# A change to a kernel

A Trainium2 kernel in Tile. Each change is traced through the code before it is run; then its result is given, and at the end why.

## The inputs

From the reference program:

~~~python
D_MODEL = 1024
BATCH = 1
SEQ = 512
DEPTH = 1
N_MEM = 256
HEAD_DIM = 64
NSA_HEADS = 8
NSA_KV_HEADS = 2
NSA_GROUP = NSA_HEADS // NSA_KV_HEADS
NSA_WIDTH = NSA_HEADS * HEAD_DIM
KV_WIDTH = NSA_KV_HEADS * HEAD_DIM
RWKV_HEADS = 8
RWKV_WIDTH = RWKV_HEADS * HEAD_DIM
MIX_WIDTH = NSA_WIDTH + RWKV_WIDTH
CMP_LEN = 32
CMP_STRIDE = 16
CMP_HIDDEN = 256
SEL_BLOCK = 64
SEL_TOP = 16
WINDOW = 512
Q_BLOCK = 128
DECAY_LORA = 64
AAA_LORA = 64
GATE_LORA = 128
N_BUCKETS = 32
MAX_DISTANCE = 2048
XATTN_HEADS = 4
XATTN_HEAD = D_MODEL // XATTN_HEADS
D_FF = -(-(8 * D_MODEL) // (3 * 256)) * 256
RMS_EPS = 1e-6
LNX_EPS = 64e-5
FORCE_SCORE = 1e4
NEG_SCORE = -1e9
NSA_SIZES = (NSA_WIDTH,) + (KV_WIDTH,) * 6 + (NSA_HEADS * 3,)
RWKV_SIZES = (RWKV_WIDTH,) * 3 + (DECAY_LORA, AAA_LORA, GATE_LORA)
NSA_COLS = sum(NSA_SIZES)
RWKV_COLS = sum(RWKV_SIZES)
IN_COLS = NSA_COLS + RWKV_COLS
kernel_name = 'hybrid_nsa_rwkv7_block'
~~~

The reference program's inputs, by name, type and shape:

~~~text
x: float32 [1, 512, 1024]
mem: float32 [1, 256, 1024]
rel_bias: float32 [32, 8]
norm_f_g: float32 [1024]
norm_mix_g: float32 [1, 1024]
w_in: float32 [1, 1024, 3096]
nsa_gate_b: float32 [1, 24]
cmp_pe_k: float32 [1, 32, 64]
cmp_pe_v: float32 [1, 32, 64]
cmp_k_w1: float32 [1, 2048, 256]
cmp_k_b1: float32 [1, 256]
cmp_k_w2: float32 [1, 256, 64]
cmp_v_w1: float32 [1, 2048, 256]
cmp_v_b1: float32 [1, 256]
cmp_v_w2: float32 [1, 256, 64]
rwkv_mu: float32 [1, 1792]
rwkv_w0: float32 [1, 512]
rwkv_w_up: float32 [1, 64, 512]
rwkv_a0: float32 [1, 512]
rwkv_a_up: float32 [1, 64, 512]
rwkv_g_up: float32 [1, 128, 512]
rwkv_k_k: float32 [1, 512]
rwkv_k_a: float32 [1, 512]
rwkv_r_k: float32 [1, 8, 64]
rwkv_lnx_w: float32 [1, 512]
rwkv_lnx_b: float32 [1, 512]
w_out: float32 [1, 1024, 1024]
norm_x_g: float32 [1, 1024]
norm_mem_g: float32 [1, 1024]
w_q_x: float32 [1, 1024, 1024]
w_kv_x: float32 [1, 1024, 2048]
w_o_x: float32 [1, 1024, 1024]
norm_ffn_g: float32 [1, 1024]
w_gate: float32 [1, 1024, 2816]
w_up: float32 [1, 1024, 2816]
w_down: float32 [1, 2816, 1024]
~~~

## The kernel

This version passes the check below. Parts that the changes do not touch are left out, as marked.

~~~python
import math
from contextlib import ExitStack
import numpy as np
import concourse.bass as bass
import concourse.tile as tile
from concourse import mybir
F32 = mybir.dt.float32
F32R = mybir.dt.float32r
AF = mybir.ActivationFunctionType
ALU = mybir.AluOpType
D = 1024
T = 512
NM = 256
DFF = 2816
NF = DFF // 128
KD = D // 128
RW0 = 1304
CW = -0.5 * math.exp(-0.5)
NQ, NT, NU = 26, 10, 4
C_ID, C_TRI, C_BONE, C_CEN, C_MASK, C_VAL = 0, 128, 256, 384, 512, 640
def _constants():
    p = np.arange(128)
    same = (p[:, None] // 64) == (p[None, :] // 64)
    ident = np.eye(128)
    tri = same & (p[:, None] <= p[None, :])
    bone = same * 1.0
    cen = ident - bone / 64.0
    s = p[:, None] % 64
    c = p[None, :]
    mask = np.where(c < 64, s < c, s <= c - 64)
    val = (p[:, None] >= 31) * 1.0
    cst = np.concatenate([ident, tri, bone, cen, mask, val], axis=1).astype(np.float32)
    dist = np.arange(640) - 127
    n = np.maximum(dist, 0)
    nf = np.maximum(n, 1).astype(np.float32)
    large = 16 + (np.log(nf / np.float32(16)) / math.log(2048 / 16) * 16).astype(np.int32)
    bucket = np.where(n < 16, n, np.minimum(large, 31))
    oneh = np.zeros((33, 640), np.float32)
    live = dist >= 0
    oneh[bucket[live], np.arange(640)[live]] = 1.0
    oneh[32, ~live] = 1.0
    return cst, oneh
INV_LAG, CH_LAG = 28.0, 1.4
ADJ, MUL = {}, {}
class Threads:
    def __init__(self, mark, **pools):
        self.clock, self.q, self.ev, self.n, self.mark = 0.0, [], {}, 0, mark
        self.pools = pools
    def add(self, prio, name, gen, at=0.0):
        self.q.append([prio, self.n, max(at, self.clock), None, gen, name, 0])
        self.n += 1
    def done(self, ev, lag=0.0):
        self.ev[ev] = self.clock + lag
    def fits(self, t):
        return t[3] is None or (isinstance(t[3], dict) and all(self.pools[p] >= n for p, n in t[3].items()))
    def free(self, **kw):
        for p, n in kw.items():
            self.pools[p] += n
    def run(self):
        while self.q:
            for t in self.q:
                if isinstance(t[3], str) and t[3] in self.ev:
                    t[2], t[3] = max(t[2], self.ev[t[3]]) + ADJ.get(t[5].split()[0] + ":%d" % t[6], 0.0), None
            live = [t for t in self.q if self.fits(t)]
            assert live, (self.pools, [(t[5], t[6], t[3]) for t in self.q])
            ready = [t for t in live if t[2] <= self.clock]
            if not ready:
                self.clock = min(t[2] for t in live)
                continue
            t = min(ready, key=lambda t: (t[0], t[1]))
            if t[3]:
                for p, n in t[3].items():
                    self.pools[p] -= n
                t[3] = None
            self.mark(t[5] + ":%d" % t[6])
            t[6] += 1
            try:
                y = next(t[4])
            except StopIteration:
                self.q.remove(t)
                continue
            if isinstance(y, (str, dict)):
                t[3] = y
            else:
                t[2] = self.clock + y * MUL.get(t[5].split()[0], 1.0) + ADJ.get(t[5].split()[0] + ":%d" % t[6], 0.0)
def _body(ctx, tc, I, out, dbg=None, upto=99, mark=lambda s: None):
    nc = tc.nc
    V, A, G, PE = nc.vector, nc.scalar, nc.gpsimd, nc.tensor
    ps1 = bass.MemoryType.PSUM
    cp = ctx.enter_context(tc.tile_pool(name="cp", bufs=1))
    pp = ctx.enter_context(tc.tile_pool(name="pp", bufs=1))
    qp = ctx.enter_context(tc.tile_pool(name="qp", bufs=1, space=ps1))
    dp = ctx.enter_context(tc.tile_pool(name="dp", bufs=1, space=bass.MemoryType.DRAM))
    cnt = [0]
    def nm(s):
        cnt[0] += 1
        return f"{s}_{cnt[0]}"
    def mk(tag, bufs):
        def f(shape=(128, 512), dt=F32, n=tag):
            return pp.tile(list(shape), dt, tag=tag, bufs=bufs, name=nm(n))
        return f
    def mkp(tag, bufs, w=512):
        def f(shape=None, n=tag):
            return qp.tile(list(shape or (128, w)), F32, tag=tag, bufs=bufs, name=nm(n))
        return f
    tX = mk("XN", 2)
    tQ = mk("Q", NQ)
    tT = mk("T", NT)
    tU = mk("U", NU)
    tI = mk("WI", 1)
    tW = mk("W", 2)
    tH = mk("WH", 2)
    tL = mk("WL", 2)
    t5 = mk("s512", 5)
    t1 = mk("s1k", 5)
    tS = mk("st", 12)
    pA, pB, pC, pD, pS = mkp("A", 2), mkp("B", 2), mkp("C", 1), mkp("D", 1), mkp("S", 2)
    v32 = lambda t: t.bitcast(F32)
    th = Threads(mark, Q=NQ - 7, T=NT, U=NU)
    def small(shape, n):
        return cp.tile(list(shape), F32, tag=nm(n), name=nm(n))
    def after(ins, first):
        tc.add_manual_dep(ins.ins, first.ins.name,
                          mybir.DependencyInfo(mybir.DependencyClass.NoSync, mybir.DependencyReason.DATA), reason="order")
        return ins
    last = [None]
    def pin(ins, cost):
        if last[0] is not None:
            after(ins, last[0])
        last[0] = ins
        th.clock += cost
        return ins
    def free(ap):
        n = 1
        for d in ap.shape[1:]:
            n *= d
        return n
    def mm(o, l, r, start, stop):
        m, n = free(l), free(r)
        if l.dtype == F32R:
            c = (0.055 if m <= 64 else 0.107) if n <= 128 else n * 0.000422
        elif m <= 32:
            c = 0.04
        elif m <= 64:
            c = max(0.08, n * 0.0009 + 0.02)
        else:
            c = max(0.214, n * 0.00168)
        return pin(PE.matmul(o, lhsT=l, rhs=r, start=start, stop=stop, skip_group_check=True), c)
    def tr(o, i, idn):
        return pin(PE.transpose(o, i, idn), 0.109 if i.shape[0] > 64 else 0.056)
    def D_(name, ap):
        if dbg is not None and name in dbg:
            nc.sync.dma_start(dbg[name], ap)
    def bcast(src, n, off=0, parts=128):
        return bass.AP(tensor=src.tensor, offset=src.offset + off, ap=[[0, parts], [1, n]])
    mark("params")
    def gain(n):
        g = tQ([128, 1024], n="gain")
        return g, A.dma_start(g, bcast(I[n], 1024))
    xt = [tQ([128, 1024], n="x") for _ in range(4)]
    cst = small([128, 641], "cst")
    x_load = lambda i: nc.sync.dma_start(xt[i], I["x"][0, i * 128:(i + 1) * 128, :])
    x_load(0)
    gmix, _ = gain("norm_mix_g")
    x_load(1)
    A.dma_start(cst, I["cst"])
    x_load(2)
    x_load(3)
    ident, tri = cst[:, 0:128], cst[:, 128:256]
    bones, cen, mask2 = cst[:, 256:384], cst[:, 384:512], cst[:, 512:640]
    valid0 = cst[:, 640:641]
    rows = tT([70, 128], n="rows")
    plist = [("rwkv_mu", 14), ("rwkv_k_k", 4), ("rwkv_k_a", 4), ("rwkv_r_k", 4),
             ("rwkv_a0", 4), ("rwkv_lnx_w", 4), ("rwkv_lnx_b", 4),
             ("cmp_pe_k", 16), ("cmp_pe_v", 16)]
    off = {}
    r0 = 0
    for n, k in plist:
        off[n] = r0
        r0 += k
    pcol = small([128, 70], "pcol")
    col = lambda n, k: pcol[:, off[n] + k:off[n] + k + 1]
    omu, oka, ha0, kst = small([128, 14], "omu"), small([128, 4], "oka"), small([128, 4], "ha0"), small([128, 2], "kst")
    bones_r = cp.tile([128, 128], F32R, tag="bones_r", name="bones_r")
    G.memset(kst[:, 0:1], -0.5)
    G.memset(kst[:, 1:2], 64e-5)
    mhalf = kst[:, 0:1]
    def param_loads():
        for n, k in plist:
            a = I[n][0]
            if len(a.shape) == 2:
                a = a.rearrange("a b -> (a b)")
            nc.sync.dma_start(rows[off[n]:off[n] + k, :], a.rearrange("(k p) -> k p", p=128))
        nc.sync.dma_start(aup[64:128, :], I["rwkv_a_up"][0])
        nc.sync.dma_start(wup[0:64, :], I["rwkv_w_up"][0])
        nc.sync.dma_start(wup[64:65, :], I["rwkv_w0"])
        nc.sync.dma_start(gb, bcast(I["nsa_gate_b"], 24))
    def params():
        pt = pB(n="pt")
        tr(pt[:, :70], rows, ident[:70, :70])
        V.tensor_copy(pcol, pt[:, :70])
        V.tensor_scalar(omu, pcol[:, 0:14], -1.0, 1.0, op0=ALU.mult, op1=ALU.add)
        V.tensor_scalar(oka, pcol[:, off["rwkv_k_a"]:off["rwkv_k_a"] + 4], -1.0, 1.0, op0=ALU.mult, op1=ALU.add)
        V.tensor_scalar(ha0, pcol[:, off["rwkv_a0"]:off["rwkv_a0"] + 4], 0.5, None, op0=ALU.mult)
        V.tensor_copy(bones_r, bones)
    def rstd(x):
        sq, ss = [tT(n="sq") for _ in range(2)], tS([128, 2], n="ss")
        A.activation(sq[0], x[:, 0:512], AF.Square, accum_out=ss[:, 0:1])
        V.tensor_tensor_reduce(out=sq[1], in0=x[:, 512:1024], in1=x[:, 512:1024], scale=1.0, scalar=D * 1e-6,
                               op0=ALU.mult, op1=ALU.add, accum_out=ss[:, 1:2])
        V.tensor_scalar(ss[:, 0:1], ss[:, 0:1], ss[:, 1:2], 1.0 / D, op0=ALU.add, op1=ALU.mult)
        G.tensor_tensor(ss[:, 1:2], ss[:, 0:1], mhalf, op=ALU.pow)
        return ss[:, 1:2]
    def scaled(x, g, keep):
        r = rstd(x)
        ys = []
        for h in range(2):
            hs = slice(h * 512, h * 512 + 512)
            y = tT(n="xs") if keep else x[:, hs]
            if h == 0:
                V.scalar_tensor_tensor(y, x[:, hs], r, g[:, hs], op0=ALU.mult, op1=ALU.mult)
            else:
                A.activation(y, x[:, hs], AF.Copy, scale=r)
                G.tensor_tensor(y, y, g[:, hs], op=ALU.mult)
            ys.append(y)
        return ys
    def flip(ys, dst):
        for h in range(2):
            p = pB([128, 4, 128], n="tr")
            for k in range(4):
                tr(p[:, k], ys[h][:, k * 128:(k + 1) * 128], ident)
            for z, (H, L) in enumerate(dst(h)):
                n = H.shape[1]
                split(H, L, p[:, z * n:z * n + n])
            yield 0
    def norm_tile(x, g, dst, keep):
        ys = scaled(x, g, keep)
        th.free(T=2)
        yield 4.0
        yield from flip(ys, dst)
    def split(H, L, src, eng=None):
        A.copy(H, src)
        (eng or V).tensor_sub(L, src, v32(H))
    class Feat:
        def __init__(self, *HL):
            self.HL, self.per = HL, KD // len(HL)
        def h(self, k, sl=slice(None), z=0):
            return self.HL[k // self.per][z][:, k % self.per, sl]
        def l(self, k, sl=slice(None)):
            return self.h(k, sl, 1)
        def dst(self, i):
            sl = slice(i * 128, (i + 1) * 128)
            def f(h):
                if self.per == KD:
                    return [[x[:, h * 4:h * 4 + 4, sl] for x in self.HL[0]]]
                n = len(self.HL) // 2
                return [[x[:, :, sl] for x in p] for p in self.HL[h * n:h * n + n]]
            return f
    def qpair(n):
        t = tQ([128, 2, 512], F32R, n=n)
        return t[:, 0, :], t[:, 1, :]
    def wload(parts, kt, cols, dst=None, eng=None):
        w = tW([128, kt, cols], n="w")
        for sl, c0, s in parts:
            nc.sync.dma_start(w[sl, :, c0:c0 + s.shape[2]], s)
        h, l = dst or (tH([128, kt, cols], F32R, n="wh"), tL([128, kt, cols], F32R, n="wl"))
        split(h, l, w, eng)
        return h, l
    ALLP = slice(0, 128)
    def wcols(name, c0, n, k0=0, k1=KD):
        return I[name][0].rearrange("(k p) c -> p k c", p=128)[:, k0:k1, c0:c0 + n]
    def proj(p, W, xn, sl=slice(0, T)):
        WH, WL = W
        for k in range(KD):
            mm(p[:, sl], WH[:, k, :], xn.h(k, sl), k == 0, False)
            mm(p[:, sl], WH[:, k, :], xn.l(k, sl), False, False)
            mm(p[:, sl], WL[:, k, :], xn.h(k, sl), False, k == KD - 1)
            yield 0
    def bulk(items):
        W = items[0][0]()
        for n, (ld, run, *_) in enumerate(items):
            nxt = None
            if n + 1 < len(items):
                if len(items[n + 1]) > 2:
                    yield items[n + 1][2]
                nxt = items[n + 1][0]()
            yield from run(W)
            W = nxt
    def feat_item(parts, xn, fin, bank=None, need=None):
        def ld():
            return wload(parts, KD, 128)
        def run(W):
            p = (bank or pA)(n="pj")
            yield from proj(p, W, xn())
            if need:
                yield need
            fin(p)
        return ld, run
    def duo(xn, ev, one, two):
        def ld():
            return [wload(one[0], KD, 128), wload(two[0], KD, 128)]
        def run(W):
            p = [one[1](n="pj"), two[1](n="pj")]
            for h in range(2):
                for i in range(2):
                    yield f"{ev}{2 * h + i}"
                for z in range(2):
                    yield from proj(p[z], W[z], xn(), slice(h * 256, h * 256 + 256))
            for z, x in enumerate((one, two)):
                if len(x) > 3:
                    yield x[3]
                x[2](p[z])
# ... lines 313 to 315 left out
    def start():
        ys = [scaled(xt[i], gmix, False) for i in range(4)]
        yield 6.0
        for i in range(4):
            yield from flip(ys[i], xn.dst(i))
            th.done(f"xn{i}", 1.5)
            yield 1.0
        th.free(Q=5)
        params()
    def mix(p, m, o):
        tmp = tT(n="tmp")
        G.memset(tmp[:, 0:1], 0.0)
        A.activation(tmp[:, 1:512], p[:, 0:511], AF.Copy, scale=col("rwkv_mu", m))
        V.scalar_tensor_tensor(o, p, omu[:, m:m + 1], tmp, op0=ALU.mult, op1=ALU.add)
# ... lines 330 to 332 left out
    def lora_fin(p):
        mix(p, 12, wdad)
        G.memset(thd[64:65, :], 1.0)
        A.activation(thd[0:64, :], wdad[0:64, :], AF.Tanh)
        th.done("lora", 3.0)
    def gd_fin(p):
        mix(p, 13, sgd)
        A.activation(sgd, sgd, AF.Tanh, scale=0.5)
        G.tensor_scalar(sgd, sgd, 0.5, 0.5, op0=ALU.mult, op1=ALU.add)
    AR, AM, BKt, VT, rkv = {}, {}, {}, {}, {}
    oT = {}
    WC = small([128, 4, 8], "WC")
    def bsum(x, n, al):
        H, L = al(dt=F32R, n="bh"), al(dt=F32R, n="bl")
        split(H, L, x)
        yield 2.5
        p = pS(n=n)
        mm(p, bones_r, H, True, False)
        mm(p, bones_r, L, False, True)
        yield p
    def rkv_item(j, m):
        def fin(p):
            o = tT(n="rkv")
            mix(p, 4 * m + j, o)
            rkv[j, m] = o
            th.done(f"rkv{j}{m}", 2.0)
        return feat_item([(ALLP, 0, wcols("w_in", RW0 + 512 * m + j * 128, 128))], xn1, fin, need=dict(T=1))
    ndr = dp.tile([128, 32, 32], F32, name="ndr")
    ndv = ndr.rearrange("(h e j c) s t -> h e j s c t", h=2, e=2, j=4, c=8)
    bdr = dp.tile([4, 128, 512], F32, name="bdr")
    def rwkv_pair(j):
# ... lines 364 to 367 left out
        yield dict(T=2)
        p = pS(n="z")
        for i in range(4):
            mm(p[:, i * 128:(i + 1) * 128], thd[:, i * 128:(i + 1) * 128], wup[:, j * 128:(j + 1) * 128], True, True)
        tw = tT(n="thw")
        A.activation(tw, p, AF.Tanh, scale=0.5)
        p = pS(n="za")
        mm(p, aup[64:128, j * 128:(j + 1) * 128], wdad[64:128, :], True, True)
        av = tT(n="a")
# ... lines 377 to 379 left out
        yield 4.0
        p = pS(n="cum")
        for i in range(4):
            mm(p[:, i * 128:(i + 1) * 128], tw[:, i * 128:(i + 1) * 128], tri, True, True)
# ... lines 384 to 438 left out
        for e in range(2):
            am = tQ([128, 8, 128], n="AM")
            sl = slice(e * 64, e * 64 + 64)
            for hf in range(2):
                p = pB(n="sc")
                for c in range(4):
                    cc = hf * 4 + c
# ... lines 446 to 465 left out
        for e in range(2):
            p = pB(n="bkt")
            pv = p.rearrange("p (c d) -> p c d", c=8)
            for c in range(8):
# ... lines 470 to 475 left out
        if j == 0:
            yield dict(Q=2)
        p = pB(n="vt")
        pv = p.rearrange("p (c d) -> p c d", c=8)
        for c in range(8):
# ... lines 481 to 484 left out
        for hf in range(2):
# ... lines 486 to 490 left out
    def inverse():
# ... lines 492 to 503 left out
        ydr = dp.tile([128, 32, 32], F32, name="ydr")
        V.tensor_copy(nb[0:64], yb[0:64].rearrange("p s t -> p t s"))
        xdr = dp.tile([64, 32, 32], F32, name="xdr")
# ... lines 507 to 522 left out
        LT = {}
        for g in range(2):
            LT[g] = tU([128, 16, 32], n="LT")
            p = (pC, pS)[g](n="lt")
            pv = p.rearrange("p (b t) -> p b t", b=16)
            for jj in range(2):
# ... lines 529 to 536 left out
        for g in range(2):
            p = (pC, pS)[g](n="y12")
            pv = p.rearrange("p (b t) -> p b t", b=16)
            for jj in range(2):
# ... lines 541 to 549 left out
            yield 0
        th.add(0, "chain", chain(), th.clock + 1.0)
    HEADS = [(j, e, e * 64) for j in range(4) for e in range(2)]
    def chain():
        yield "vt"
        def own(q):
            p = pS([128, 2, 4, 64], n="zv")
            for c in (2 * q, 2 * q + 1):
                for j, e, o in HEADS:
                    r = slice(64 - o, 128 - o)
                    mm(p[o:o + 64, c % 2, j, :], AM[j][e][r, c, 0:64], VT[c // 4][r, c % 4, j, :], True, True)
            z = tU([128, 2, 4, 64], n="zv")
            A.copy(z, p)
            return z
        zv = own(0)
        yield CH_LAG
        p = pC([128, 2, 4, 64], n="ch")
        S = None
        for c in range(8):
# ... lines 569 to 571 left out
            if c > 0:
                for j, e, o in HEADS:
                    mm(p[o:o + 64, 0, j, :], AR[j][o:o + 64, c, 0:64], S[o:o + 64, j, :], True, True)
                Z = t1([128, 4, 64], n="Z")
                V.tensor_add(Z, p[:, 0], zv[:, c % 2])
                yield CH_LAG
            else:
                Z = zv[:, 0]
# ... lines 580 to 587 left out
            if c < 7:
# ... lines 589 to 591 left out
                if c == 0:
                    V.tensor_copy(Sn, p[:, 0])
                else:
                    G.tensor_tensor(Sn, S, WC[:, :, c:c + 1].broadcast_to([128, 4, 64]), op=ALU.mult)
                    V.tensor_add(Sn, p[:, 0], Sn)
# ... lines 597 to 601 left out
            S = Sn
            yield CH_LAG
        th.done("chain", 1.0)
        th.free(Q=16, U=4)
        yield dict(Q=1)
        gup = tQ([128, 512], n="gup")
        A.dma_start(gup, I["rwkv_g_up"][0])
        for j in range(4):
# ... lines 610 to 626 left out
            yield 6.0
            p = pS(n="g")
            mm(p, gup[:, j * 128:(j + 1) * 128], sgd, True, True)
            V.tensor_mul(rs, p, rs)
# ... lines 631 to 637 left out
    def cv_item(b):
        c0, pe = ((512, "cmp_pe_k"), (640, "cmp_pe_v"))[b]
        def fin(p):
# ... lines 641 to 647 left out
            for g in range(2):
                for par in range(2):
                    sl = slice(par * 64, par * 64 + 64)
                    s = (kv if par == g else kvs)[sl, :]
                    s = bass.AP(tensor=s.tensor, offset=s.offset + par, ap=[list(s.ap[0]), [2, 16], [16, 31]])
                    (V if par == g else G).tensor_tensor(bl[sl, :, g, 0:31], s, pec[sl].broadcast_to([64, 16, 31]), op=ALU.add)
            blks[b] = bl
            th.done(f"blk{b}", 8.0)
            th.free(T=2)
        return feat_item([(ALLP, 0, wcols("w_in", c0, 128))], xn1, fin, need=dict(Q=1, T=2))
    KK = []
    def k_item(br):
        def fin(p):
            if br == 0:
                KK.extend(tQ([128, 2, 512], F32R, n="K") for _ in range(2))
            split(KK[0][:, br, :], KK[1][:, br, :], p)
        return feat_item([(ALLP, 0, wcols("w_in", (768, 1024)[br], 128))], xn1, fin, need=None if br else dict(Q=2))
    Vt = []
    gates, gb = small([128, 4, 24], "gates"), small([128, 24], "gb")
    vacc = []
    def vg_item(k0, k1):
        def ld():
            return wload([(ALLP, 0, wcols("w_in", 896, 128, k0, k1)), (ALLP, 128, wcols("w_in", 1152, 152, k0, k1))], k1 - k0, 280)
        def run(W):
            WH, WL = W
            if k0 == 0:
                vacc.extend([pA(n="vg"), pA(n="vg"), pS(n="vg"), pS(n="vg")])
            for i in range(4):
                sl = slice(i * 128, i * 128 + 128)
# ... lines 677 to 695 left out
    def q_item(jp):
        def fin(p):
            H, L = qpair("q")
            A.activation(H, p, AF.Copy, scale=0.125)
            V.scalar_tensor_tensor(L, p, 0.125, v32(H), op0=ALU.mult, op1=ALU.subtract)
            qT[jp] = (H, L)
            th.done(f"q{jp}", 2.0)
        return feat_item([(ALLP, 0, wcols("w_in", jp * 64, 64)), (ALLP, 64, wcols("w_in", 256 + jp * 64, 64))], xn1, fin, need=dict(Q=1))
    Kc, VcB = [], small([64, 128], "VcB")
    cmph = []
    def cmp_item(q):
        def ld():
            w = tW([128, 2, 2, 256], n="w1")
            for b, n in enumerate(("cmp_k_w1", "cmp_v_w1")):
                nc.sync.dma_start(w[:, b], I[n][0].rearrange("(k p) c -> p k c", p=128)[:, q * 2:q * 2 + 2, :])
            return w
        def run(w):
            if q == 0:
                yield "blk0"
                yield "blk1"
                cmph.append(pD(n="cmph"))
            for k in range(2):
                kt = q * 2 + k
# ... lines 719 to 726 left out
    def compress():
# ... lines 728 to 745 left out
        yield 7.0
        pt = pB(n="ht")
        for k in range(2):
            tr(pt[:, k * 128:k * 128 + 128], hb[:, k * 128:k * 128 + 128], ident)
        hT = tT([128, 2, 128], n="hT")
        A.copy(hT.rearrange("p a b -> p (a b)"), pt[:, 0:256])
        Kc.extend(cp.tile([128, 64], F32R, tag=f"Kc{z}", name=f"Kc{z}") for z in range(2))
# ... lines 753 to 755 left out
        yield 1.0
        pk = pB(n="kc")
        for g in range(2):
            for k in range(2):
# ... lines 760 to 769 left out
    udr = dp.tile([8, 640], F32, name="udr")
    def bias():
# ... lines 772 to 778 left out
        for h in range(2):
            p = pB(n="ub")
            mm(p[0:8, 0:320], rb, oh[:, h * 320:h * 320 + 320], True, True)
            V.tensor_copy(ub[:, h * 320:h * 320 + 320], p[0:8, 0:320])
# ... lines 783 to 785 left out
    def bt_load(jp):
        b = tQ([128, 2, 512], n="Bt")
        for a in range(2):
            s = udr[4 * a + jp:4 * a + jp + 1, :]
            A.dma_start(b[:, a, :], bass.AP(tensor=s.tensor, offset=s.offset, ap=[[1, 128], [1, 512]]))
        BT[jp] = b
    def unit(u):
        jp, i = u // 4, u % 4
        yield dict(T=4 if i < 2 else 6)
        n, ncm = 128 * (i + 1), 8 * i + 7
        qs = slice(i * 128, i * 128 + 128)
        Bt = BT[jp]
        qH, qL = qT[jp]
        KH, KL = KK
        mx, sm = tS([128, 2, 3], n="mx"), tS([128, 2, 3], n="sm")
        pc = t5([128, 64], n="pc")
        G.memset(pc, 0.0)
        pcs = pB(n="pcs")
        mm(pcs[:, 0:64], qH[:, qs], Kc[0], True, False)
        mm(pcs[:, 0:64], qH[:, qs], Kc[1], False, False)
        mm(pcs[:, 0:64], qL[:, qs], Kc[0], False, True)
        for a in range(2):
            cs = slice(a * 32, a * 32 + ncm)
            V.tensor_tensor_reduce(out=pc[:, cs], in0=pcs[:, cs], in1=Bt[:, a, 128 * i + 96::-16], scale=-1.0, scalar=3e38,
                                   op0=ALU.add, op1=ALU.min, accum_out=mx[:, a, 0:1])
            A.activation(pc[:, cs], pc[:, cs], AF.Exp, bias=mx[:, a, 0:1], scale=-1.0, accum_out=sm[:, a, 0:1])
        ST = []
        for a in range(2):
            sl = slice(a * 64, a * 64 + 64)
            if i < 2:
                f = pS(n="ps")[:, 0:2 * n].rearrange("p (a b) -> p a b", a=2)
                regs = [(f, slice(0, 2))]
                f = [f[:, 0], f[:, 1]]
            else:
                f = [pS(n="ps")[:, 0:n] for _ in range(2)]
                regs = [(f[b], slice(b, b + 1)) for b in range(2)]
            for o, bs in regs:
                kh, kl = KH[sl, bs, 0:n], KL[sl, bs, 0:n]
                mm(o, qH[sl, qs], kh, True, False)
                mm(o, qH[sl, qs], kl, False, False)
                mm(o, qL[sl, qs], kh, False, True)
            if i < 2:
                s2 = tT([128, 2, n], n="S")
                s2 = [s2[:, 0], s2[:, 1]]
            else:
                s2 = [tT([128, n], n="S") for _ in range(2)]
            for br in range(2):
                s = s2[br]
                V.tensor_tensor_reduce(out=s, in0=f[br], in1=Bt[:, a, n - 1::-1], scale=-1.0, scalar=3e38,
                                       op0=ALU.add, op1=ALU.min, accum_out=mx[:, a, br + 1:br + 2])
                A.activation(s, s, AF.Exp, bias=mx[:, a, br + 1:br + 2], scale=-1.0,
                             accum_out=sm[:, a, br + 1:br + 2])
                ST.append(s)
            if a == 0 and i >= 2:
                yield 0.5 + 0.0026 * n
        V.reciprocal(sm.rearrange("p a b -> p (a b)"), sm.rearrange("p a b -> p (a b)"))
        gv = gates[:, i, :].rearrange("p (a r) -> p a r", a=2)[:, :, 3 * jp:3 * jp + 3]
        V.tensor_mul(sm, sm, gv)
        if i == 0:
            V.tensor_scalar(sm[:, :, 0], sm[:, :, 0], valid0, None, op0=ALU.mult)
        V.tensor_tensor(pc.rearrange("p (a c) -> p a c", a=2), pc.rearrange("p (a c) -> p a c", a=2),
                        sm[:, :, 0:1].broadcast_to([128, 2, 32]), op=ALU.mult)
        for br in range(2):
            for a in range(2):
                s = ST[a * 2 + br]
                (G if br == 1 and a == 0 else V).tensor_scalar(s, s, sm[:, a, br + 1:br + 2], None, op0=ALU.mult)
        th.done(f"s{u}", 0.5)
        if i == 3:
            th.free(Q=2 if jp < 3 else 4)
        yield 3.0 + 0.004 * n
        if i > 0:
            yield f"pv{jp}"
        else:
            if not oTset[0]:
                oTset[0] = True
            if jp > 0:
                yield f"o{jp - 1}"
            PVb[jp] = pD(n="pv")
        pv = PVb[jp]
        pt = pB(n="pct")
        tr(pt[0:64, 0:128], pc, ident)
        pcT = t5([64, 128], n="pcT")
        V.tensor_copy(pcT, pt[0:64, 0:128])
        def scores_T(brs):
            r = []
            for a in range(2):
                pt = pB(n="pt")
                m = 0
                for br in brs:
                    for k in range(i + 1):
                        tr(pt[:, m:m + 128], ST[a * 2 + br][:, k * 128:k * 128 + 128], ident)
                        m += 128
                w = tT([128, m], n="PT")
                if a == 0:
                    A.copy(w, pt[:, 0:m])
                else:
                    V.tensor_copy(w, pt[:, 0:m])
                r.append(w)
            return r
        for brs in ([(0, 1)] if i < 2 else [(0,), (1,)]):
            PT = scores_T(brs)
            th.free(T=2)
            yield 0.7 + 0.0012 * n
            if brs[0] == 0:
                mm(pv[:, qs], VcB, pcT, i == 0, False)
                if i == 0:
                    th.done(f"pv{jp}")
            m = 0
            for br in brs:
                for k in range(i + 1):
                    for a in range(2):
                        mm(pv[a * 64:a * 64 + 64, qs], Vt[0][:, k, br * 128 + a * 64:br * 128 + a * 64 + 64],
                           PT[a][:, m:m + 128], False, br == 1 and k == i)
                    m += 128
            if brs[0] == 0 and i >= 2:
                pass
        th.free(T=2)
        th.done(f"u{u}")
        if i == 3:
            if jp == 3:
                th.free(Q=1)
            yield dict(Q=1)
            oT[jp] = qpair("oT")
            split(*oT[jp], pv)
            th.done(f"o{jp}", 1.5)
    def attention():
        yield "Kc"
        for u in range(16):
            if u % 4 == 0:
                yield f"q{u // 4}"
                if u == 0:
                    yield dict(Q=1)
                    bt_load(0)
                if u < 12:
                    yield dict(Q=1)
                    bt_load(u // 4 + 1)
            if u >= 2:
                yield f"u{u - 2}"
            th.add(2, "attention", unit(u), th.clock)
            yield f"s{u}"
    mn, kx, vx, mt, kxt = [], {}, {}, [], [None]
    def mem_load(dep):
        tmp = tX([128, 3, 1024], n="mem")
        gm = tmp[:, 2]
        after(nc.sync.dma_start(gm, bcast(I["norm_mem_g"], 1024)), dep)
        for i in range(2):
            mt.append(tmp[:, i])
            after(nc.sync.dma_start(mt[i], I["mem"][0, i * 128:(i + 1) * 128, :]), dep)
        m2 = tX([128, 2, KD, 256], F32R, n="mn")
        mn.append(Feat([m2[:, 0], m2[:, 1]]))
        for i in range(2):
            yield dict(T=2)
            yield from norm_tile(mt[i], gm, mn[0].dst(i), False)
        kxt[0] = tX([128, KD, 2, 256], F32R, n="kx")
        th.done("mn", 1.5)
    def kx_item(k):
        def ld():
            return wload([(ALLP, 0, wcols("w_kv_x", k * 128, 128))], KD, 128)
        def run(W):
            yield "mn"
            p = pA(n="kx")
            WH, WL = W
            o = p[:, 0:256]
            for d in range(KD):
                h, l = mn[0].h(d), mn[0].l(d)
                mm(o, WH[:, d, :], h, d == 0, False)
                mm(o, WH[:, d, :], l, False, False)
                mm(o, WL[:, d, :], h, False, d == KD - 1)
                yield 0
            kx[k] = (kxt[0][:, k, 0, :], kxt[0][:, k, 1, :])
            split(kx[k][0], kx[k][1], o)
        return ld, run
    vxa = {}
    def vx_item(hf, q):
        def ld():
            return wload([(ALLP, 0, wcols("w_kv_x", 1024 + hf * 512, 512, q * 2, q * 2 + 2))], 2, 512)
        def run(W):
            yield "mn"
            h, w = W
            if q == 0:
                vxa[hf] = [pA(n="vx") for _ in range(2)]
            for k2 in range(2):
                k = q * 2 + k2
                for i in range(2):
                    sl = slice(i * 128, i * 128 + 128)
                    xh, xl = mn[0].h(k, sl), mn[0].l(k, sl)
                    o = vxa[hf][i]
                    mm(o, xh, h[:, k2], k == 0, False)
                    mm(o, xh, w[:, k2], False, False)
                    mm(o, xl, h[:, k2], False, k == KD - 1)
                yield 0
            if q == 3:
                yield dict(Q=2)
                for i in range(2):
                    vx[i, hf] = qpair("vx")
                    split(*vx[i, hf], vxa[hf][i])
        return ld, run
    xr, acc = [], {}
    def wout_item(hf, q):
        cs = slice(hf * 512, hf * 512 + 512)
        wv = I["w_out"][0]
        def ld():
            if q < 2:
                parts = [(slice(a * 64, a * 64 + 64), 0,
                          wv[a * 256 + q * 128:a * 256 + q * 128 + 128, cs].rearrange("(k d) c -> d k c", d=64)) for a in range(2)]
            else:
                parts = [(ALLP, 0, wcols("w_out", hf * 512, 512, q * 2, q * 2 + 2))]
            return wload(parts, 2, 512)
        def run(W):
            h, w = W
            if hf == 0:
                for k2 in range(2):
                    yield f"o{q * 2 + k2}"
            if q == 0:
                acc[hf] = [pA(n="acc"), pA(n="acc"), pS(n="acc"), pS(n="acc")] if hf == 0 else \
                    [pB(n="acc"), pB(n="acc"), pC(n="acc"), pD(n="acc")]
            for k2 in range(2):
                k = q * 2 + k2
                for i in range(4):
                    sl = slice(i * 128, i * 128 + 128)
                    o = acc[hf][i]
                    mm(o, oT[k][0][:, sl], h[:, k2], k == 0, False)
                    mm(o, oT[k][0][:, sl], w[:, k2], False, False)
                    mm(o, oT[k][1][:, sl], h[:, k2], False, k == KD - 1)
                    yield 0
            if q == 3:
                for i in range(4):
                    V.tensor_add(xr[i][:, cs], acc[hf][i], xr[i][:, cs])
                    if hf == 1:
                        D_(f"x1_{i}", xr[i])
                if hf == 1:
                    th.free(Q=8)
                    for i in range(4):
                        th.done(f"x1_{i}", 0.8 * (i + 1))
        return ld, run
    def xr_load(dep):
        for i in range(4):
            xr.append(tQ([128, 1024], n="xr"))
            after(nc.sync.dma_start(xr[i], I["x"][0, i * 128:(i + 1) * 128, :]), dep)
    def norm_all(name, f, g, ev, done):
        name.append(f)
        for i in range(4):
            def one(i=i):
                yield f"{ev}_{i}"
                yield dict(T=4)
                yield from norm_tile(xr[i], g, f.dst(i), True)
                th.free(T=2)
                th.done(f"{done}{i}", 1.5)
            th.add(1, "norm", one(), th.clock)
        th.free(Q=0)
    xn2, xq, ox = [], {}, {}
    def xq_fin(k):
        def fin(p):
            H, L = xq[k] = qpair("xq")
            A.activation(H, p, AF.Copy, scale=1.0 / 16)
            V.scalar_tensor_tensor(L, p, 1.0 / 16, v32(H), op0=ALU.mult, op1=ALU.subtract)
            if k == 1:
                th.free(Q=1)
            if k == 7:
                th.free(Q=8)
            if k % 2 == 1:
                th.add(1, "xatt", xhead(k // 2), th.clock + 2.0)
        return fin
    def xq_part(k):
        return [(ALLP, 0, wcols("w_q_x", k * 128, 128))]
    def xhead(hx):
        P4 = []
        yield dict(T=2)
        for i in range(4):
            sl = slice(i * 128, i * 128 + 128)
            ps = pS(n="xs")[:, 0:256]
            for d in range(2):
                xh, xl = xq[hx * 2 + d]
                kh, kl = kx[hx * 2 + d]
                mm(ps, xh[:, sl], kh, d == 0, False)
                mm(ps, xh[:, sl], kl, False, False)
                mm(ps, xl[:, sl], kh, False, d == 1)
            st = tS([128, 2], n="st")
            V.tensor_reduce(st[:, 0:1], ps, axis=mybir.AxisListType.X, op=ALU.max, negate=True)
            if i % 2 == 0:
                pr2 = tT([128, 2, 256], n="xp")
            pr = pr2[:, i % 2, :]
            A.activation(pr, ps, AF.Exp, bias=st[:, 0:1], accum_out=st[:, 1:2])
            V.reciprocal(st[:, 1:2], st[:, 1:2])
            V.tensor_scalar(pr, pr, st[:, 1:2], None, op0=ALU.mult)
            P4.append(pr)
            if i > 0:
                yield 1.2
        th.free(Q=2)
        yield 2.5
        yield dict(T=4)
        PT = []
        for m in range(2):
            pt = pB(n="xpt")
            for i in range(4):
                tr(pt[:, i * 128:i * 128 + 128], P4[i][:, m * 128:m * 128 + 128], ident)
            H, L = tT(dt=F32R, n="xpH"), tT(dt=F32R, n="xpL")
            split(H, L, pt)
            PT.append((H, L))
        th.free(T=2)
        yield 2.0
        for d in range(2):
            po = pS(n="xo")
            hf, c0 = (hx * 256 + d * 128) // 512, (hx * 256 + d * 128) % 512
            for m in range(2):
                vh, vl = vx[m, hf]
                ph_, pl_ = PT[m]
                cs = slice(c0, c0 + 128)
                mm(po, vh[:, cs], ph_, m == 0, False)
                mm(po, vh[:, cs], pl_, False, False)
                mm(po, vl[:, cs], ph_, False, m == 1)
            if d == 1:
                th.free(T=4)
            yield dict(Q=1)
            ox[hx * 2 + d] = qpair("ox")
            split(*ox[hx * 2 + d], po)
            th.done(f"ox{hx * 2 + d}", 1.8)
            if hx == 3 and d == 1:
                th.free(Q=4)
            yield 0
    wo1 = []
    def wo_item(hf, q):
        cs = slice(hf * 512, hf * 512 + 512)
        def ld():
            if hf == 1:
                dst = tuple(tQ([128, 2, 512], F32R, n="wo") for _ in range(2))
                wo1.append(dst)
            return wload([(ALLP, 0, wcols("w_o_x", hf * 512, 512, q * 2, q * 2 + 2))], 2, 512, dst if hf else None)
        def run(W):
            h, w = W
            if hf == 1 and q < 3:
                return
            if q == 0:
                acc[2] = [pA(n="acc"), pA(n="acc"), pC(n="acc"), pD(n="acc")]
            if hf == 0:
                for k2 in range(2):
                    k = q * 2 + k2
                    yield f"ox{k}"
                    for i in range(4):
                        sl = slice(i * 128, i * 128 + 128)
                        o = acc[2][i]
                        mm(o, ox[k][0][:, sl], h[:, k2], k == 0, False)
                        mm(o, ox[k][0][:, sl], w[:, k2], False, False)
                        mm(o, ox[k][1][:, sl], h[:, k2], False, k == KD - 1)
                        yield 0
                if q == 3:
                    for i in range(4):
                        V.tensor_add(xr[i][:, cs], acc[2][i], xr[i][:, cs])
                return
            for i in range(4):
                sl = slice(i * 128, i * 128 + 128)
                o = (pS if i % 2 else pB)(n="acc")
                for k in range(KD):
                    wh, wl = wo1[k // 2][0][:, k % 2], wo1[k // 2][1][:, k % 2]
                    mm(o, ox[k][0][:, sl], wh, k == 0, False)
                    mm(o, ox[k][0][:, sl], wl, False, False)
                    mm(o, ox[k][1][:, sl], wh, False, k == KD - 1)
                    yield 0
                V.tensor_add(xr[i][:, cs], o, xr[i][:, cs])
                D_(f"x2_{i}", xr[i])
                th.done(f"x2_{i}", 0.8)
            th.free(Q=16)
        return (ld, run, dict(Q=2)) if hf else (ld, run)
    xn3, hid = [], {}
    pgs = {}
    def ffn_part(f, up):
        return [(ALLP, 0, wcols("w_up" if up else "w_gate", f * 128, 128))]
    def gate_fin(f):
        return lambda p: pgs.__setitem__(f, p)
    def up_fin(f):
        def fin(p):
            pg = pgs[f]
            t = tT(n="th")
            A.activation(t, pg, AF.Tanh, scale=0.5)
            V.scalar_tensor_tensor(t, t, 1.0, pg, op0=ALU.add, op1=ALU.mult)
            V.scalar_tensor_tensor(t, t, 0.5, p, op0=ALU.mult, op1=ALU.mult)
            hid[f] = qpair("hid")
            split(*hid[f], t)
            th.done(f"hid{f}", 5.0)
            if f == 0:
                th.free(Q=1)
        return fin
    NR = 4
    wdr, gf = [], []
    def down_item(k):
        def ld():
            src = I["w_down"][0, k * 128:k * 128 + 128, :].rearrange("p (o c) -> p o c", o=1)
            dst = None
            if k >= NF - NR:
                if not wdr:
                    wdr.extend(tX([128, NR, 1024], F32R, n="wdr") for _ in range(2))
                z = k - NF + NR
                dst = (wdr[0][:, z:z + 1], wdr[1][:, z:z + 1])
            return wload([(ALLP, 0, src)], 1, 1024, dst)
        def step(o, k, i, hf, h, w):
            sl, cs = slice(i * 128, i * 128 + 128), slice(hf * 512, hf * 512 + 512)
            mm(o, hid[k][0][:, sl], h[:, cs], k == 0, False)
            mm(o, hid[k][0][:, sl], w[:, cs], False, False)
            mm(o, hid[k][1][:, sl], h[:, cs], False, k == NF - 1)
        def run(W):
            h, w = W
            if k == 0:
                acc[3] = [pA(n="acc"), pA(n="acc"), pB(n="acc"), pB(n="acc"), pS(n="acc"), pS(n="acc"), pC(n="acc"), pD(n="acc")]
                yield "hid20"
            if k < NF - NR:
                for i in range(4):
                    for hf in range(2):
                        step(acc[3][2 * i + hf], k, i, hf, h[:, 0], w[:, 0])
                        yield 0
                th.free(Q=1)
            elif k == NF - 1:
                yield "hid21"
                for i in range(4):
                    for hf in range(2):
                        for z in range(NR):
                            step(acc[3][2 * i + hf], NF - NR + z, i, hf, wdr[0][:, z], wdr[1][:, z])
                            yield 0
                        cs = slice(hf * 512, hf * 512 + 512)
                        V.tensor_add(xr[i][:, cs], acc[3][2 * i + hf], xr[i][:, cs])
                    r = rstd(xr[i])
                    for hf in range(2):
# ... lines 1207 to 1210 left out
    def call(f, need=None):
        def run(W):
            if need:
                yield need
            f()
        return (lambda: None), run
    def wait(ev):
        def run(W):
            yield ev
        return (lambda: None), run
    def spawn_pair(j):
        return call(lambda: th.add(1, f"pair {j}", rwkv_pair(j), th.clock))
    dep = {}
    def note(n):
        return call(lambda: dep.__setitem__(n, last[0]))
    items = [duo(xn1, "xn", ([(ALLP, 0, wcols("w_in", RW0 + 1536, 128))], pA, lora_fin),
                 ([(ALLP, 0, wcols("w_in", RW0 + 1664, 128))], pA, gd_fin))]
    for j in (0, 1):
        items += [spawn_pair(j)] + [rkv_item(j, m) for m in (1, 0, 2)]
# ... lines 1230 to 1240 left out
    items += [call(lambda: th.add(4, "mem", mem_load(last[0]), th.clock))]
    items += [kx_item(k) for k in range(8)] + [wait("chain")] + [vx_item(0, q) for q in range(4)]
    items += [call(lambda: xr_load(last[0]), dict(Q=4))]
    items += [wout_item(hf, q) for hf in range(2) for q in range(4)]
    def x_norm():
        g, i = gain("norm_x_g")
        after(i, last[0])
        f = Feat(*[[tQ([128, 2, T], F32R, n="xn") for _ in range(2)] for _ in range(4)])
        norm_all(xn2, f, g, "x1", "xn2")
    items += [call(x_norm, dict(Q=9))] + [vx_item(1, q) for q in range(4)]
    items += [duo(lambda: xn2[0], "xn2", (xq_part(0), pA, xq_fin(0), dict(Q=1)), (xq_part(1), pA, xq_fin(1), dict(Q=1)))] + \
        [feat_item(xq_part(k), lambda: xn2[0], xq_fin(k), need=dict(Q=1)) for k in range(2, 8)] + [wo_item(0, q) for q in range(4)] + [wo_item(1, q) for q in range(4)]
    def f_norm():
        g, i = gain("norm_ffn_g")
        after(i, last[0])
        f = Feat([tX([128, KD, T], F32R, n="xn") for _ in range(2)])
        norm_all(xn3, f, g, "x2", "xn3")
    k = len(items) - 1
    items.insert(k, call(f_norm, dict(Q=1)))
    def gf_load():
        g, i = gain("norm_f_g")
        after(i, last[0])
        gf.append(g)
    fx = lambda: xn3[0]
    items += [duo(fx, "xn3", (ffn_part(0, 0), pA, gate_fin(0)), (ffn_part(0, 1), pC, up_fin(0), dict(Q=1)))]
    for f in range(1, NF):
        items += [feat_item(ffn_part(f, 0), fx, gate_fin(f)), feat_item(ffn_part(f, 1), fx, up_fin(f), (pC, pD)[f % 2], dict(Q=1))]
    items += [down_item(k) for k in range(2)] + [call(gf_load, dict(Q=1))] + [down_item(k) for k in range(2, NF)]
    def main():
        first = items[0][0]()
        param_loads()
        items[0] = (lambda: first, items[0][1])
        yield 0
        yield from bulk(items)
# ... lines 1275 to 1278 left out
_INS = ['x', 'mem', 'rel_bias', 'norm_f_g', 'norm_mix_g', 'w_in', 'nsa_gate_b', 'cmp_pe_k', 'cmp_pe_v',
# ... lines 1280 to 1284 left out
def kernel(**inputs):
# ... lines 1286 to 1292 left out
    for name, a in given.items():
        arrays[f"in_{name}_dram"] = a
        args[name] = nc.dram_tensor(f"in_{name}_dram", a.shape, mybir.dt.from_np(a.dtype), kind="ExternalInput").ap()
    out = nc.dram_tensor("out_0_dram", (1, T, D), F32, kind="ExternalOutput").ap()
# ... lines 1297 to 1302 left out
~~~

## The check

Each version is built for the chip and then run in the instruction-level simulator with its race detector on. The run must end, and the outputs must be finite and agree with the reference within bounds. A version can fail by a data race, a semaphore race, a deadlock, NaN or inf, wrong values, a read of memory that it has not written, or a refusal by the build. The simulator fills memory that was never written with NaN and refuses most reads of bytes that still belong to an earlier tile. Tile gives a tile its slot at its first write; tiles of one tag take their slots in the order in which the code first writes them, while other ready work may be reordered; a deadlock over slots is found when the kernel is built.

## Change 1, to the kernel above

~~~diff
--- before.py
+++ after.py
@@ -41,7 +41,7 @@
     oneh[32, ~live] = 1.0
     return cst, oneh
 INV_LAG, CH_LAG = 28.0, 1.4
-ADJ, MUL = {}, {}
+ADJ, MUL = {}, {"chain":1.5}
 class Threads:
     def __init__(self, mark, **pools):
         self.clock, self.q, self.ev, self.n, self.mark = 0.0, [], {}, 0, mark
~~~

### Trace

1. The diff has one hunk. `ADJ, MUL = {}, {}` becomes `ADJ, MUL = {}, {"chain":1.5}`. No shape, index, tag, operand or engine changes. The entry is read only in `Threads.run`, so it can change only the order in which the Python threads emit instructions.

2. Which lines read the value? `t[2] = self.clock + y * MUL.get(t[5].split()[0], 1.0) + ADJ.get(...)`. The thread is named by `th.add(0, "chain", chain(), th.clock + 1.0)`, so the key `"chain"` matches. Yields that are strings or dicts take the other branch (`t[3] = y`), so event and pool waits are untouched. `th.clock + 1.0` and `th.done("chain", 1.0)` are not scaled.

3. Actual numbers: `CH_LAG` is 1.4, so each chain pause becomes 2.1. At c = 0 the printed pauses are the one after `own(0)` and the one at the loop's end. A middle trip, c = 4, adds the pause after `V.tensor_add(Z, p[:, 0], zv[:, c % 2])`. At c = 7 the `if c < 7` update is skipped. In the tail `yield 6.0` becomes 9.0 for each of four j. The chain body ends perhaps 10 to 20 model microseconds later, and the tail spreads by at least 12 more. Part of `chain` is left out.

4. Can a later emission read something unwritten or race? Within `chain` the order is unchanged: `S = Sn` follows its writers, and `zv` comes from `own`. Across threads, consumers wait on events: `wait("chain")` before `vx_item(0, q)`, and `yield f"o{q * 2 + k2}"` in `wout_item`. Tile generates semaphores from the traced accesses, so a new emission order gets new waits. Host dictionaries such as `oT[k]` are read after those events. Data, semaphore and value faults close here.

5. Does the pool arithmetic still close? `th.free(Q=16, U=4)` comes later, and then `yield dict(Q=1)`. A thread short of Q parks on its dict until `fits` holds. The chain's U and Q have already been taken, and its printed loop asks for no pool, so it reaches the free. The assertion `assert live` is not provoked by delay alone in the printed lines.

6. PSUM slots are not in `pools`. `pC` is held by `p = pC([128, 2, 4, 64], n="ch")` across the loop. Later printed `pC` users are `wout_item` with hf = 1, `wo_item` and the FFN, all behind `wait("chain")` in `items`. That bank closes.

7. `pS` has two slots. Could a holder straddle a late chain emission? `vg_item` takes two `pS` at k0 = 0 and keeps them across items. The chain emits `own(q)` through `pS` after `yield "vt"`. Where `"vt"` fires and where vg sits are left out, so that relation cannot be checked. A start delay is not introduced: the first `own(0)` comes before any scaled pause.

8. The harder case is `wout_item(0, 0)`: after o0 and o1 it takes `[pA, pA, pS, pS]` and holds them until q = 3, which needs o4 to o7. The chain tail uses `p = pS(n="g")` for each j. If main takes those slots before the last tail `pS`, that matmul waits for `acc` to be released, while `pin` puts the remaining `acc` matmuls behind it on the tensor queue. That would be a cycle found at build.

9. What separates them? `wait("chain")` fires before the tail, and `vx_item(0, q)` costs about 4·12·0.216 ≈ 10 microseconds of PE time, less than a tail of four times 9.0. `call(lambda: xr_load(last[0]), dict(Q=4))` gates on Q, but the chain has just freed 16. So order rests on main arriving late, not on an event.

10. Is it met? Attention units also use `pS` for jp = 2 and 3, so the unmodified schedule must reach `wout_item(0, 0)` only after those scores. That implies main is held by the mem and kx work (`mem_load` at priority 4, waiting for T) and attention's PE time. Sixteen units at roughly 3 to 7 microseconds each are about 70 to 100 in total, longer than the chain's pauses. A chain at priority 0 that overlaps attention has slack, but the added 25 to 35 microseconds could consume it. The omitted items and tail lines prevent an exact count.

11. Weighing: memory safety and values close on Tile's dependency tracking and the events. An exposed ordering is the tail's `pS(n="g")` against `acc[0]`; no printed event closes it, only model time. The printed lines do not force the collision, since attention likely covers the longer chain. The forecast is a narrow pass, with a slot deadlock at build as the alternative.

Verdict before the run: it passes the check (chance of passing: 57 in 100).

### Result

The version deadlocked.

~~~text
DeadlockException: Deadlock detected!
Tile wh_760_4304 (needed by I-4306, InstTensorCopy from kernel.py::242) is waiting for a slot of tag 'WH' of pool 'pp' (bufs=2); all of that tag's slots are held by wh_720_4163, wh_727_4178.
Tile g_733_4201 (needed by I-4202, InstMatmult from kernel.py::148) is waiting for a slot of tag 'S' of pool 'qp' (bufs=2); all of that tag's slots are held by acc_731_4184, acc_732_4185.
Tile w_782_4441 (needed by I-4442, InstDMACopy from kernel.py::265) is waiting for a slot of tag 'W' of pool 'pp' (bufs=2); all of that tag's slots are held by w_759_4302, w_779_4411.
If the tiles on a line above must be live at the same time, raise bufs= for their tag or give some of them another tag.
  line 1297, in kernel: with tile.TileContext(nc) as tc:
~~~

## Trying a fix

Step 8 found it: `g_733_4201`, the tail's gate product, waits for tag `S`, both slots held by `acc_731_4184` and `acc_732_4185` of `wout_item(0, 0)`. Waiting on every `o` event before taking `acc` replaces step 9's timing margin; the scaled chain pauses stay.

~~~diff
--- before.py
+++ after.py
@@ -995,6 +995,6 @@
             h, w = W
             if hf == 0:
-                for k2 in range(2):
-                    yield f"o{q * 2 + k2}"
+                for k in range(KD):
+                    yield f"o{k}"
             if q == 0:
                 acc[hf] = [pA(n="acc"), pA(n="acc"), pS(n="acc"), pS(n="acc")] if hf == 0 else \
~~~

All eight outputs are emitted before `acc` takes both `S` slots, so neither the chain tail nor a late attention unit can queue behind them. Main already waited for these events by q = 3 and frees no pool in between, so no new wait cycle should appear. Everything before this wait is emitted as before. The remaining risk is a later slot order that the shifted model clock alters, or left-out tail lines. A pass is likely. Chance of passing: 87 in 100.

The patched version passed the check.

The run confirms the cause for the check; the version was not run on a chip. The patch cures the fault: the `S` slots are now taken only after events `o0` to `o7`, and `"chain":1.5` stays. It gives up any overlap of the first hf = 0 `acc` matmuls with the chain tail or with the attention work that ends in `o2` and `o3`. That `o7` is announced after the tail's last `pS` rests on left-out lines.

## Why change 1 failed

The rule comes from Tile: a tile waits until a slot of its tag is released, and tag `S` has `bufs=2`. A release that stands behind the waiting matmul in the order that `pin` fixes never comes. Before the change no event protected these lines, since `th.done("chain", 1.0)` precedes the tail; model time did.

On a chip. The build stops while the instructions are being ordered, so no program exists and nothing reaches a chip.

The trace in hindsight. Step 8 named the exact cycle. The wrong steps are 10 and 11: "attention likely covers the longer chain". That rested on a rough total for attention, not on a count of when main arrives, although step 9 had already written "order rests on main arriving late, not on an event", and had a 10-microsecond `vx_item` run against a 36-microsecond tail. `vx_item(0, q)` is 48 matmuls at 0.216, about 10.4, so that number stands.

Step 10's "added 25 to 35 microseconds" is not derived. The printed chain pauses are 16 (one after `own(0)`, eight at loop ends, seven after `Z`), each 0.7 longer, so 11.2; the tail adds 4 × 3.0 = 12.0; together 23.2 from printed lines. Its "about 70 to 100" for attention does not follow either: sixteen units at 3 to 7 are 48 to 112. Its inference that the unmodified schedule reaches `wout_item(0, 0)` only after the scores of jp = 2 and 3 stands.

What the printed code showed before the run: inside `wout_item` only `o0` and `o1` gate the two `pS` taken at `q == 0`, the earlier waits in `items` for `"chain"` and for `Q` can be met before the tail ends, attention's `o0` and `o1` say nothing of the tail, and `pS` is not in `pools`. So no printed `yield` holds main back until the tail has taken its last `pS`. An unprotected cycle whose slack the change consumes should have outweighed a guess about slack.

To carry over. When a change shifts emission times in such a host-side scheduler, list every slot tag that the scheduler's pools do not count, and for each holder kept across yields whose release needs instructions emitted later, find the event that orders it against the other users; if only model time does and the change can use up its slack, treat the change as a likely slot deadlock.
